# A change to a kernel

A Trainium2 kernel in Tile. Each change is traced through the code before it is run; then its result is given, and at the end why.

## The inputs

From the reference program:

~~~python
D_MODEL = 1024
BATCH = 1
SEQ = 256
DEPTH = 1
ATTN_HEADS = 8
ATTN_WIDTH = D_MODEL // 2
ATTN_HEAD_DIM = ATTN_WIDTH // ATTN_HEADS
MLSTM_HEADS = 4
MLSTM_WIDTH = D_MODEL - ATTN_WIDTH
MLSTM_HEAD_DIM = MLSTM_WIDTH // MLSTM_HEADS
IN_COLS = 3 * ATTN_WIDTH + 2 * MLSTM_WIDTH
CONV_WIDTH = 4
MLSTM_CHUNK = 64
MOBA_BLOCK = 256
MOBA_TOPK = 3
MOBA_QCHUNK = 32
D_FF = ((8 * D_MODEL // 3 + 127) // 128) * 128
N_MOD = 9
EPS = 1e-6
kernel_name = 'hymba_moba_mlstm_macaron_adaln'
_first_inputs = setup_inputs
_narrow_inputs = setup_inputs
~~~

The reference program's inputs, by name, type and shape:

~~~text
x: float32 [1, 256, 1024]
c: float32 [1, 1024]
w_ada: float32 [1, 1024, 9216]
b_ada: float32 [1, 9216]
ffn1_norm: float32 [1, 1024]
ffn1_w_gate: float32 [1, 1024, 2816]
ffn1_w_up: float32 [1, 1024, 2816]
ffn1_w_down: float32 [1, 2816, 1024]
mix_norm: float32 [1, 1024]
w_in: float32 [1, 1024, 2560]
conv_w: float32 [1, 4, 512]
conv_b: float32 [1, 512]
w_q_m: float32 [1, 4, 128, 128]
w_k_m: float32 [1, 4, 128, 128]
w_v_m: float32 [1, 4, 128, 128]
w_if: float32 [1, 1536, 8]
b_if: float32 [1, 8]
mlstm_norm: float32 [1, 512]
mlstm_skip: float32 [1, 512]
attn_norm: float32 [1, 512]
w_out: float32 [1, 1024, 1024]
ffn2_norm: float32 [1, 1024]
ffn2_w_gate: float32 [1, 1024, 2816]
ffn2_w_up: float32 [1, 1024, 2816]
ffn2_w_down: float32 [1, 2816, 1024]
final_norm: float32 [1024]
~~~

## The kernel

This version passes the check below. Parts that the changes do not touch are left out, as marked.

~~~python
from contextlib import ExitStack
import numpy as np
import concourse.bass as bass
import concourse.tile as tile
from concourse import mybir
from concourse._compat import with_exitstack
from concourse.masks import make_identity
F32 = mybir.dt.float32
F32R = mybir.dt.float32r
BF16 = mybir.dt.bfloat16
AF = mybir.ActivationFunctionType
ALU = mybir.AluOpType
AX = mybir.AxisListType
P = 128
T = 256
D = 1024
ND = 8
NF = 22
NFA = (8, 0, 3)
W = T + 2
NH = 4
AH = 8
EPS = 1e-6
# ... lines 24 to 31 left out
C_MN = 124
C_SK = 128
C_AN = 132
C_BIF = 136
NSM = 137
@with_exitstack
def layer(ctx: ExitStack, tc: tile.TileContext, i, out: bass.AP):
    nc = tc.nc
    act, dve, pool, pe, sp = nc.scalar, nc.vector, nc.gpsimd, nc.tensor, nc.sync
    cst = ctx.enter_context(tc.tile_pool(name="cst", bufs=1))
    wp = ctx.enter_context(tc.tile_pool(name="wp", bufs=1))
    tmp = ctx.enter_context(tc.tile_pool(name="tmp", bufs=3))
    psp = ctx.enter_context(tc.tile_pool(name="psp", bufs=1, space=bass.MemoryType.PSUM))
    cnt = [0]
# ... lines 46 to 52 stand in the diff
        return tmp.tile([P, T], dt, tag=tag, name=nm(tag), bufs=bufs)
    def as32(ap):
        return ap.bitcast(F32)
    def const(shape, dt, name):
        return cst.tile(shape, dt, tag=name, name=name)
    def dma(out, in_):
        return tc.keep_in_program_order(sp.dma_start(out, in_))
    def tables(name):
        tc.keep_in_program_order(act.preload_act_table_set(name))
    c_row = wp.tile([1, D], F32, tag="ada", name="c_row", bufs=3)
    x_sb = const([P, ND, T], F32, "x")
    sm = const([P, NSM], F32, "sm")
    dma(c_row, i["c"])
    dma(x_sb[:, 0:4], i["x"][:, 0:4])
    dma(x_sb[:, 4:8], i["x"][:, 4:8])
    dma(sm, i["small"])
    eps_t = const([P, 1], F32, "eps")
    dve.memset(eps_t, EPS)
    tables("natural_log_exp_and_others")
# ... lines 72 to 75 left out
    ident = const([P, P], F32, "ident")
    make_identity(nc, ident)
    pw = bank("a")
    for _ in range(5):
        pe.matmul(pw[:, 0:P], ident, ident, start=True, stop=True)
    c_bc = const([P, D], F32, "c_bc")
    for k in range(2):
        pc = bank("m")
        pe.matmul(pc, ones_1, c_row[:, k * 512:(k + 1) * 512], start=True, stop=True)
        act.activation(c_bc[:, k * 512:(k + 1) * 512], pc, AF.Copy)
# ... lines 86 to 91 left out
    maskt = const([P, T], F32, "maskt")
    pool.memset(maskt, 0.0)
    pool.affine_select(out=maskt, in_=maskt, compare_op=ALU.is_ge, fill=NEG, base=0,
                       pattern=[[1, T]], channel_multiplier=-1)
    ohc = const([P, NH, NH], F32, "ohc")
    pool.memset(ohc, 0.0)
    for h in range(NH):
        pool.memset(ohc[:, h, h:h + 1], 1.0)
    oh32 = const([36, NH, P], F32, "oh32")
    pool.memset(oh32, 0.0)
    for base in (0, 32):
        pool.affine_select(out=oh32, in_=oh32, compare_op=ALU.not_equal, fill=1.0, base=base,
                           pattern=[[1, NH], [0, P]], channel_multiplier=-1)
# ... lines 105 to 128 stand in the diff
        return hi[:, b0:b0 + n], lo[:, b0:b0 + n]
    def mm3(ps, w, b0, xh, xl, start, stop):
        hi, lo = part(w, b0, P)
        pe.matmul(ps, hi, xh, start=start, stop=False, skip_group_check=True)
        pe.matmul(ps, lo, xh, start=False, stop=False, skip_group_check=True)
        pe.matmul(ps, hi, xl, start=False, stop=stop, skip_group_check=True)
    mod = const([P, 72], F32, "mod")
    b1 = const([P, 72], F32, "b1")
    dve.tensor_scalar(b1, sm[:, 0:72], 1.0, None, ALU.add)
    gs = [const([P, ND], F32, f"gs{k}") for k in range(3)]
    sh = [const([P, ND], F32, f"sh{k}") for k in range(3)]
    gt = [const([P, ND], F32, f"gt{k}") for k in range(3)]
    NCOL = [C_N1, C_N2, C_N3]
    def ada(col, on_pool=False):
        t = wp.tile([P, D], F32, tag="ada", name=nm("ada"), bufs=3)
        dma(t, i["ada"][col])
        if on_pool:
            pr = wp.tile([P, D], F32, tag="prod", name=nm("prod"), bufs=1)
            pool.tensor_tensor(pr, t, c_bc, ALU.mult)
            junk = wp.tile([P, D], BF16, tag="junk2", name=nm("junk"), bufs=1)
            act.activation(junk, pr, AF.Copy, accum_out=mod[:, col:col + 1])
        else:
            junk = wp.tile([P, D], BF16, tag="junk", name=nm("junk"), bufs=1)
            dve.scalar_tensor_tensor(junk, t, 1.0, c_bc, ALU.mult, ALU.mult,
                                     accum_out=mod[:, col:col + 1])
    def ada_norm_fin(k, a, b):
        s0 = 24 * k
        dve.tensor_tensor(sh[k][:, a:b], mod[:, s0 + a:s0 + b], sm[:, s0 + a:s0 + b], ALU.add)
        t = tmp.tile([P, ND], F32, tag="fin", name=nm("fin"), bufs=2)
        dve.tensor_tensor(t[:, a:b], mod[:, s0 + 8 + a:s0 + 8 + b], b1[:, s0 + 8 + a:s0 + 8 + b], ALU.add)
        dve.tensor_tensor(gs[k][:, a:b], t[:, a:b], sm[:, NCOL[k] + a:NCOL[k] + b], ALU.mult)
    def ada_gate_fin(k):
        s0 = 24 * k + 16
        dve.tensor_tensor(gt[k], mod[:, s0:s0 + 8], b1[:, s0:s0 + 8], ALU.add)
        if k != 1:
            dve.tensor_scalar(gt[k], gt[k], 0.5, None, ALU.mult)
    def norm_jobs(k, on_pool=False):
        r = [lambda c=c: ada(24 * k + c, on_pool or c % 2) for c in range(16)]
        return r + [lambda: ada_norm_fin(k, 0, 8)]
    def gate_jobs(k, on_pool=False):
        r = [lambda c=c: ada(24 * k + 16 + c, on_pool or c % 2) for c in range(8)]
        return r + [lambda: ada_gate_fin(k)]
    def newton(r0, v, shape, tag):
        q = tmp.tile(shape, F32, tag="nw" + tag, name=nm("nw"), bufs=1)
        dve.scalar_tensor_tensor(q, r0, -0.5, r0, ALU.mult, ALU.mult)
        dve.tensor_tensor(q, q, v, ALU.mult)
        dve.scalar_tensor_tensor(r0, q, 1.5, r0, ALU.add, ALU.mult)
    def rstd_of(parts, scale=1.0, tag="m", pre=True):
        ps = bank(tag)[:, 0:T]
        for n, s in enumerate(parts):
            pe.matmul(ps, ones_m, s, start=(n == 0), stop=(n == len(parts) - 1))
        v = t256("rv", bufs=1)
        dve.tensor_scalar(v, ps, scale, EPS, ALU.mult, ALU.add)
        r = t256("rr", bufs=2)
        l = t256("rl", bufs=1)
        if pre:
            tables("natural_log_exp_and_others")
        act.activation(l, ps, AF.Ln, bias=eps_t, scale=scale)
        act.activation(r, l, AF.Exp, scale=-0.5)
        newton(r, v, [P, T], "x")
        return r
    hh = const([P, ND, W], F32R, "hh")
    hl = const([P, ND, W], F32R, "hl")
    def norm_h(k, d, r):
        t = t256("ht")
        dve.scalar_tensor_tensor(t, x_sb[:, d], gs[k][:, d:d + 1], r, ALU.mult, ALU.mult)
        act.activation(hh[:, d, 0:T], t, AF.Identity, bias=sh[k][:, d:d + 1])
        dve.scalar_tensor_tensor(hl[:, d, 0:T], t, sh[k][:, d:d + 1], as32(hh[:, d, 0:T]), ALU.add, ALU.subtract)
    def pre_h(k, d):
        act.activation(hh[:, d, 0:T], x_sb[:, d], AF.Copy, scale=gs[k][:, d:d + 1])
        dve.scalar_tensor_tensor(hl[:, d, 0:T], x_sb[:, d], gs[k][:, d:d + 1], as32(hh[:, d, 0:T]),
                                 ALU.mult, ALU.subtract)
    def pre_shift(k):
        for c in range(2):
            act.activation(hh[:, :, T + c], sh[k], AF.Copy)
            dve.tensor_tensor(hl[:, :, T + c], sh[k], as32(hh[:, :, T + c]), ALU.subtract)
    def hilo(hi, lo, src):
        act.activation(hi, src, AF.Copy)
        dve.tensor_tensor(lo, src, as32(hi), ALU.subtract)
    acc = const([P, T], F32, "acc")
    def add_sq(d, eng):
        s = t256("sq", bufs=3)
        act.activation(s, x_sb[:, d], AF.Square)
        if d == 0:
            eng.tensor_copy(acc, s)
        elif d < ND - 1:
            eng.tensor_tensor(acc, acc, s, ALU.add)
        return s
    def residual(d, ps, g, k):
        dve.scalar_tensor_tensor(x_sb[:, d], ps, g[:, d:d + 1], x_sb[:, d], ALU.mult, ALU.add)
        if k is None:
            s = add_sq(d, pool)
            pool.tensor_scalar(fin_u[0][:, d], x_sb[:, d], sm[:, C_NF + d:C_NF + d + 1], None, ALU.mult)
            return s
        if d == ND - 1:
# ... lines 224 to 230 left out
    def finish(gh, gl, ft, g, u):
        s = t256("sl")
        act.activation(s, g, AF.Silu)
        m = t256("gm")
        dve.tensor_tensor(m, s, u, ALU.mult)
        hilo(gh[:, ft], gl[:, ft], m)
    def finish_pre(gh, gl, ft, g, u, r):
        c = tmp.tile([P, 1], F32, tag="col", name=nm("col"), bufs=3)
        act.activation(c, g[:, T:T + 1], AF.Copy)
        t = t256("ht")
        dve.tensor_tensor(t, r, g[:, 0:T], ALU.mult)
        s = t256("sl")
        act.activation(s, t, AF.Silu, bias=c)
        t2 = t256("ht")
        dve.tensor_tensor(t2, r, u[:, 0:T], ALU.mult)
# ... lines 246 to 268 stand in the diff
                            mm3(ps[ft][:, g * T:(g + 1) * T], w, b0, hh[:, d, 0:T], hl[:, d, 0:T],
# ... lines 270 to 290 stand in the diff
                pb = bank(ring[ft % 8])
                for d in range(ND):
                    for g in range(2):
                        b0 = (d * 2 + g) * P
# ... lines 295 to 300 stand in the diff
            for d in range(ND):
                pd = bank(ring[d % 8])
# ... lines 303 to 310 stand in the diff
    nxt_sq = [None]
    def sider(jobs, n):
        def side():
            for _ in range(n):
                if jobs:
                    jobs.pop(0)()
        return side
    sqs = []
    for d in range(ND):
        s = t256("sq", bufs=3) if d % 2 else t256("gm")
        if d % 2:
            dve.tensor_tensor(s, x_sb[:, d], x_sb[:, d], ALU.mult)
        else:
# ... lines 324 to 340 stand in the diff
                sp.dma_start(out[:, d - 1:d + 1], u[:, d - 1:d + 1])
# ... lines 342 to 401 stand in the diff
        dve.tensor_tensor(t, r, px[h][:, 0:T], ALU.mult)
        act.activation(xm[:, h, 3:T + 3], t, AF.Identity, bias=col)
        cv = t256("gm")
        cw = C_CW + h * 4
        act.activation(cv, xm[:, h, 0:T], AF.Identity, bias=sm[:, C_CB + h:C_CB + h + 1], scale=sm[:, cw:cw + 1])
# ... lines 407 to 525 stand in the diff
            pe.matmul(ps[e][:, T:384], ident_b, maskq, start=False, stop=True, skip_group_check=True)
        mx = tmp.tile([P, 4], F32, tag="mx", name=nm("mx"), bufs=2)
        for e in range(2):
# ... lines 529 to 535 stand in the diff
            act.activation(pr[:, e, 0:P], ps[e][:, 0:P], AF.Exp, bias=mx[:, e:e + 1], scale=sc,
                           accum_out=su[:, e:e + 1])
            act.activation(pr[:, e, P:384], ps[e][:, P:384], AF.Exp, bias=mx[:, 2 + e:3 + e], scale=sc,
                           accum_out=su[:, 2 + e:3 + e])
        dve.reciprocal(ri, su)
# ... lines 541 to 549 stand in the diff
            for s in range(2):
                ss = slice(s * P, (s + 1) * P)
                o = pb[:, s * T:(s + 1) * T]
# ... lines 553 to 635 stand in the diff
                mm3(po[d // 2][:, (d % 2) * T:(d % 2 + 1) * T], w, (k2 * 8 + d) * P, mh[:, k, 0:T], ml[:, k, 0:T],
                    start=(n == 0 and k2 == 0 and d % 2 == 0), stop=(n == 3 and k2 == 1))
    side(99)
    L["pre_shift"](2)
    for d in range(8):
        nxt_sq[0] = residual(d, po[d // 2][:, (d % 2) * T:(d % 2 + 1) * T], L["gt"][1], 2)
def _pack(a):
    f = np.float32
    def c(x):
        return np.ascontiguousarray(x)
    def cols(v):
        return v.reshape(-1, P).T
    r = {}
    r["x"] = c(a["x"][0].T.reshape(ND, P, T).transpose(1, 0, 2))
    r["c"] = c(a["c"].reshape(1, D))
    r["ada"] = c(a["w_ada"][0].T.reshape(72, P, D))
    sm = np.zeros((P, NSM), f)
    sm[:, 0:72] = cols(a["b_ada"][0])
    sm[:, C_N1:C_N1 + 8] = cols(a["ffn1_norm"][0])
    sm[:, C_N2:C_N2 + 8] = cols(a["mix_norm"][0])
    sm[:, C_N3:C_N3 + 8] = cols(a["ffn2_norm"][0])
    sm[:, C_NF:C_NF + 8] = cols(a["final_norm"])
    sm[:, C_CW:C_CW + 16] = a["conv_w"][0].reshape(4, NH, P).transpose(2, 1, 0).reshape(P, 16)
    sm[:, C_CB:C_CB + 4] = cols(a["conv_b"][0])
    sm[:, C_MN:C_MN + 4] = cols(a["mlstm_norm"][0])
    sm[:, C_SK:C_SK + 4] = cols(a["mlstm_skip"][0])
    sm[:, C_AN:C_AN + 4] = cols(a["attn_norm"][0])
    sm[0:4, C_BIF] = a["b_if"][0][0:4]
    sm[32:36, C_BIF] = a["b_if"][0][4:8]
    r["small"] = sm
    for n, k, nfa, per in (("1", "ffn1", NFA[0], 1), ("2", "ffn2", NFA[2], 2)):
        gu = np.stack([a[f"{k}_w_gate"][0], a[f"{k}_w_up"][0]])
        gu = gu.reshape(2, ND, P, NF, P)
        ga = gu[:, :, :, :nfa].transpose(1, 2, 3, 0, 4).reshape(ND // per, per, P, nfa * 2 * P)
        r["guA" + n] = c(ga.transpose(0, 2, 1, 3).reshape(ND // per, P, -1))
        r["guB" + n] = c(gu[:, :, :, nfa:].transpose(3, 2, 1, 0, 4).reshape(NF - nfa, P, 2048))
        dn = a[f"{k}_w_down"][0].reshape(NF, P, ND, P).transpose(2, 0, 1, 3)
        r["dn" + n] = c(dn.reshape(11, 16, P, P).transpose(0, 2, 1, 3).reshape(11, P, 2048))
    wi = a["w_in"][0].reshape(ND, P, 20, P)
    def kouter(w):
        return c(w.reshape(2, 4, P, 512).transpose(0, 2, 1, 3).reshape(2, P, 2048))
    r["wqk"] = c(np.stack([wi[:, :, 0:4], wi[:, :, 4:8]]).transpose(3, 2, 1, 0, 4).reshape(4, P, 2048))
    r["wv"] = c(wi[:, :, 8:12].reshape(ND, P, 2, T).transpose(2, 1, 0, 3).reshape(2, P, 2048))
    r["wxm"] = kouter(wi[:, :, 12:16])
    r["wz"] = c(wi[:, :, 16:20].reshape(ND, P, 2, 2, P).transpose(2, 1, 0, 3, 4).reshape(2, P, 2048))
# ... lines 681 to 688 stand in the diff
    wif[:, :, 32:36] = w[:, :, 4:8]
    r["wif"] = wif
    return r
def kernel(**inputs):
    import concourse.bacc as bacc
    from concourse.bass_utils import run_bass_kernel_spmd
    arrays = _pack({k: np.asarray(v) for k, v in inputs.items()})
    nc = bacc.Bacc("TRN2", target_bir_lowering=False, num_devices=1)
    ins = {k: nc.dram_tensor("in_" + k, v.shape, mybir.dt.from_np(v.dtype), kind="ExternalInput").ap()
           for k, v in arrays.items()}
    out = nc.dram_tensor("out", (P, ND, T), F32, kind="ExternalOutput").ap()
    with tile.TileContext(nc) as tc:
# ... lines 701 to 703 left out
    return np.ascontiguousarray(o.transpose(2, 1, 0).reshape(1, T, D))
TC={'schedule_with_timeline_sim':True}
~~~

## The check

Each version is built for the chip and then run in the instruction-level simulator with its race detector on. The run must end, and the outputs must be finite and agree with the reference within bounds. A version can fail by a data race, a semaphore race, a deadlock, NaN or inf, wrong values, a read of memory that it has not written, or a refusal by the build. The simulator fills memory that was never written with NaN and refuses most reads of bytes that still belong to an earlier tile. Tile gives a tile its slot at its first write; tiles of one tag take their slots in the order in which the code first writes them, while other ready work may be reordered; a deadlock over slots is found when the kernel is built.

## Change 1, to the kernel above

~~~diff
--- before.py
+++ after.py
@@ -46,7 +46,7 @@
     def nm(s):
         cnt[0] += 1
         return f"{s}_{cnt[0]}"
-    BANKS = {"b": 2, "m": 3, "a": 3}
+    BANKS = {"b": 2, "m": 2, "a": 4}
     def bank(tag):
         return psp.tile([P, 512], F32, tag=tag, name=nm("ps" + tag), bufs=BANKS[tag])
     def t256(tag="t", dt=F32, bufs=2):
@@ -105,24 +105,48 @@
     ohr = const([36, NH, P], F32R, "ohr")
     dve.tensor_copy(ohr, oh32)
     SP = 1024
-    def load(src, cuts=1):
-        n = src.shape[-1]
-        raw = wp.tile([P, 2048], F32, tag="raw", name=nm("raw"), bufs=4)
-        for k in range(cuts):
-            dma(raw[:, k * n // cuts:(k + 1) * n // cuts], src[:, k * n // cuts:(k + 1) * n // cuts])
-        return raw[:, 0:n]
-    def split(raw):
-        parts = []
-        n = raw.shape[-1]
-        for b in range(0, n, SP):
-            m = min(SP, n - b)
-            hi = wp.tile([P, SP], F32R, tag="whi", name=nm("whi"), bufs=5)
-            lo = wp.tile([P, SP], F32R, tag="wlo", name=nm("wlo"), bufs=5)
-            src = raw[:, b:b + m]
-            act.activation(hi[:, 0:m], src, AF.Copy)
-            dve.tensor_tensor(lo[:, 0:m], src, as32(hi[:, 0:m]), ALU.subtract)
-            parts.append((hi, lo))
-        return parts
+    chunks = [i["guA1"][d] for d in range(ND)]
+    chunks += [i["guB1"][n] for n in range(NF - NFA[0])]
+    chunks += [i["dn1"][n] for n in range(11)]
+    chunks += [i["wxm"][n] for n in range(2)] + [i["wz"][n] for n in range(2)]
+    chunks += [i["wqk"][0], i["wqk"][1], i["wv"][0], i["wqk"][2], i["wqk"][3], i["wv"][1]]
+    chunks += [i["wout"][n] for n in (2, 3, 0, 1)]
+    chunks += [i["guA2"][n] for n in range(4)]
+    chunks += [i["guB2"][n] for n in range(NF - NFA[2])]
+    chunks += [i["dn2"][n] for n in range(11)]
+    raws, parts, used = [], [], [0]
+    def raw_tile():
+        return wp.tile([P, 2048], F32, tag="raw", name=nm("raw"), bufs=4)
+    def load_to(n):
+        while len(raws) <= min(n, len(chunks) - 1):
+            src = chunks[len(raws)]
+            n1 = src.shape[-1]
+            raw = raw_tile()[:, 0:n1]
+            cuts = 1 if raws else 2
+            for k in range(cuts):
+                sl = slice(k * n1 // cuts, (k + 1) * n1 // cuts)
+                dma(raw[:, sl], src[:, sl])
+            raws.append(raw)
+    def split_to(n):
+        while len(parts) <= min(n, len(chunks) - 1):
+            raw = raws[len(parts)]
+            n1 = raw.shape[-1]
+            w = []
+            for b in range(0, n1, SP):
+                m = min(SP, n1 - b)
+                hi = wp.tile([P, SP], F32R, tag="whi", name=nm("whi"), bufs=5)
+                lo = wp.tile([P, SP], F32R, tag="wlo", name=nm("wlo"), bufs=5)
+                src = raw[:, b:b + m]
+                act.activation(hi[:, 0:m], src, AF.Copy)
+                dve.tensor_tensor(lo[:, 0:m], src, as32(hi[:, 0:m]), ALU.subtract)
+                w.append((hi, lo))
+            parts.append(w)
+    def weights(ahead=3):
+        n = used[0]
+        used[0] += 1
+        load_to(n + ahead)
+        split_to(n + 1)
+        return parts[n]
     def part(w, b0, n):
         hi, lo = w[b0 // SP]
         b0 %= SP
@@ -246,23 +270,29 @@
         m = t256("gm")
         dve.scalar_tensor_tensor(m, t2, u[:, T:T + 1], s, ALU.add, ALU.mult)
         hilo(gh[:, ft], gl[:, ft], m)
-    ring = ["b", "m", "a", "b", "m", "a", "m", "a"]
-    def ffn(k, src, side, nxt):
-        guA, guB, dn = src
+    ring = ["b", "m", "a", "a", "b", "m", "a", "a"]
+    def ffn(k, side, nxt):
         nfa = NFA[k]
         with tc.tile_pool(name=f"g{k}", bufs=1) as gp:
             gh = gp.tile([P, NF, T], F32R, name=f"gh{k}")
             gl = gp.tile([P, NF, T], F32R, name=f"gl{k}")
             if k == 0:
-                ps = [bank(t) for t in ring]
-                r = r1
-                for d in range(ND):
+                def prep(d):
                     ada(d, d > 0)
                     ada(8 + d)
-                    raw = load(guA[d], 2 if d == 0 else 1)
+                    load_to(d)
                     ada_norm_fin(0, d, d + 1)
-                    norm_h(k, d, r)
-                    w = split(raw)
+                    norm_h(k, d, r1)
+                    split_to(d)
+                ps = [bank(t) for t in ring]
+                prep(0)
+                for d in range(ND):
+                    if d + 1 < ND:
+                        prep(d + 1)
+                        w = parts[d]
+                        used[0] += 1
+                    else:
+                        w = weights(1)
                     for ft in range(nfa):
                         for g in range(2):
                             b0 = (ft * 2 + g) * P
@@ -270,21 +300,22 @@
                                 start=(d == 0 and g == 0), stop=(d == ND - 1))
                 late = [lambda ft=ft: finish(gh, gl, ft, ps[ft][:, 0:T], ps[ft][:, T:2 * T]) for ft in range(nfa)]
             else:
-                ps = [bank(t) for t in ("a", "a", "a", "m", "b", "b")]
+                ps = [bank(t) for t in ("a", "a", "a", "a", "b", "b")]
                 for d in range(ND):
                     if d % 2 == 0:
-                        w = split(load(guA[d // 2]))
+                        w = weights()
                     for n in range(6):
                         mm3(ps[n][:, 0:W], w, (d % 2 * 6 + n) * P, hh[:, d], hl[:, d],
                             start=(d == 0), stop=(d == ND - 1))
-                r = rstd_of([acc, nxt_sq[0]])
+                    if d == 1:
+                        r = rstd_of([acc, nxt_sq[0]])
                 for d in range(ND):
                     norm_h(k, d, r)
                 late = [lambda ft=ft: finish_pre(gh, gl, ft, ps[2 * ft], ps[2 * ft + 1], r) for ft in range(nfa)]
             for ft in range(nfa, NF):
                 if late:
                     late.pop(0)()
-                w = split(load(guB[ft - nfa]))
+                w = weights()
                 if late:
                     late.pop(0)()
                 side()
@@ -295,6 +326,7 @@
                         mm3(pb[:, g * T:(g + 1) * T], w, b0, hh[:, d, 0:T], hl[:, d, 0:T],
                             start=(d == 0 and g == 0), stop=(d == ND - 1))
                 finish(gh, gl, ft, pb[:, 0:T], pb[:, T:2 * T])
+            tables("natural_log_exp_and_others")
             if nxt is not None:
                 pre_shift(nxt)
             w = None
@@ -303,8 +335,8 @@
                 for ft in range(NF):
                     b = d * NF + ft
                     if b % 16 == 0:
+                        w = weights()
                         side()
-                        w = split(load(dn[b // 16]))
                     mm3(pd[:, 0:T], w, (b % 16) * P, gh[:, ft], gl[:, ft],
                         start=(ft == 0), stop=(ft == NF - 1))
                 nxt_sq[0] = residual(d, pd[:, 0:T], gt[k], nxt)
@@ -324,17 +356,26 @@
             act.activation(s, x_sb[:, d], AF.Square)
         sqs.append(s)
     r1 = rstd_of(sqs, pre=False)
-    jobs = gate_jobs(0) + norm_jobs(1) + gate_jobs(1)
-    ffn(0, (i["guA1"], i["guB1"], i["dn1"]), sider(jobs, 2), 1)
-    while jobs:
-        jobs.pop(0)()
+    jobs = norm_jobs(1) + gate_jobs(0) + gate_jobs(1) + norm_jobs(2)
+    ffn(0, sider(jobs, 2), 1)
+    px = [bank(t) for t in ("b", "b", "a", "a")]
+    for c in range(2):
+        w = weights()
+        for d4 in range(4):
+            d = c * 4 + d4
+            for h in range(NH):
+                mm3(px[h][:, 0:W], w, d4 * 512 + h * P, hh[:, d], hl[:, d], start=(d == 0), stop=(d == 7))
+            if d == 1:
+                r = rstd_of([acc, nxt_sq[0]], pre=False)
+    for d in range(ND):
+        norm_h(1, d, r)
     with tc.tile_pool(name="mix", bufs=1) as mp:
         mixer(tc, nc, i, mp, locals())
     with tc.tile_pool(name="fin", bufs=1) as fp:
         u = fin_u[0] = fp.tile([P, ND, T], F32, name="u_out")
         jobs = gate_jobs(2)
-        ffn(2, (i["guA2"], i["guB2"], i["dn2"]), sider(jobs, 1), None)
-        r = rstd_of([acc, nxt_sq[0]])
+        ffn(2, sider(jobs, 1), None)
+        r = rstd_of([acc, nxt_sq[0]], pre=False)
         for d in range(ND):
             (pool if d in (2, 5) else dve).tensor_tensor(u[:, d], u[:, d], r, ALU.mult)
             if d % 2 == 1:
@@ -342,60 +383,65 @@
 def mixer(tc, nc, i, mp, L):
     act, dve, pool, pe, sp = nc.scalar, nc.vector, nc.gpsimd, nc.tensor, nc.sync
     nm, bank, t256, as32, dma = L["nm"], L["bank"], L["t256"], L["as32"], L["dma"]
-    load, split, part, mm3, hilo = L["load"], L["split"], L["part"], L["mm3"], L["hilo"]
+    weights, part, mm3, hilo = L["weights"], L["part"], L["mm3"], L["hilo"]
     sm, hh, hl, tmp, eps_t = L["sm"], L["hh"], L["hl"], L["tmp"], L["eps_t"]
-    norm_h, residual, newton, rstd_of = L["norm_h"], L["residual"], L["newton"], L["rstd_of"]
+    residual, newton, rstd_of, tables = L["residual"], L["newton"], L["rstd_of"], L["tables"]
     ident, ident_b, maskq, maskt, ohc, ohr = (L[k] for k in ("ident", "ident_b", "maskq", "maskt", "ohc", "ohr"))
-    acc, nxt_sq = L["acc"], L["nxt_sq"]
-    def mt(shape, name, dt=F32, tag=None, bufs=1):
-        return mp.tile(shape, dt, name=nm(name), tag=tag or name, bufs=bufs)
-    raws = [load(i["wxm"][c]) for c in range(2)]
-    wT = mt([P, 12, P], "wT", tag="B")
-    dma(wT, i["wmT"])
-    wv = mt([P, NH, P], "wv")
-    dma(wv, i["wv_m"])
-    wif = mt([P, 12, 40], "wif")
-    dma(wif, i["wif"])
-    r = rstd_of([acc, nxt_sq[0]])
-    px = [bank(t) for t in ("b", "b", "a", "a")]
-    for c in range(2):
-        w = split(raws[c])
-        for d4 in range(4):
-            d = c * 4 + d4
-            for h in range(NH):
-                mm3(px[h][:, 0:W], w, d4 * 512 + h * P, hh[:, d], hl[:, d], start=(d == 0), stop=(d == 7))
-    for d in range(ND):
-        norm_h(1, d, r)
-    jobs = L["norm_jobs"](2, True)
+    nxt_sq, r, px, acc2 = L["nxt_sq"], L["r"], L["px"], L["acc"]
+    jobs = L["jobs"]
     def side(n):
         for _ in range(n):
             if jobs:
                 jobs.pop(0)()
-    pg = bank("m")
-    for h in range(NH):
-        pe.matmul(pg[:, h * 40:(h + 1) * 40], wT[:, h], wif[:, h * 3], start=(h == 0), stop=False,
-                  skip_group_check=True)
-        pe.matmul(pg[:, h * 40:(h + 1) * 40], wT[:, 4 + h], wif[:, h * 3 + 1], start=False, stop=True,
-                  skip_group_check=True)
-        pe.matmul(pg[:, 160 + h * 40:160 + (h + 1) * 40], wT[:, 8 + h], wif[:, h * 3 + 2], start=False,
-                  stop=True, skip_group_check=True)
-    wg = mt([P, 8, 40], "wg")
-    act.activation(wg, pg[:, 0:320], AF.Copy)
-    pqk = bank("m")
-    for h in range(NH):
-        pe.matmul(pqk[:, h * P:(h + 1) * P], wT[:, h], wT[:, 4 + h], start=(h == 0), stop=(h == NH - 1),
-                  skip_group_check=True)
-    wqk = mt([P, NH, P], "wqk")
-    act.activation(wqk, pqk, AF.Copy, scale=float(P) ** -0.5)
-    vmean = mt([P, NH], "vmean")
-    dve.tensor_reduce(vmean, wv, AX.X, ALU.add)
-    dve.tensor_scalar(vmean, vmean, 1.0 / P, None, ALU.mult)
-    for h in range(NH):
-        dve.tensor_scalar(wv[:, h], wv[:, h], vmean[:, h:h + 1], None, ALU.subtract)
+    def mt(shape, name, dt=F32, tag=None, bufs=1):
+        return mp.tile(shape, dt, name=nm(name), tag=tag or name, bufs=bufs)
+    def pairs(dst, fn):
+        w = weights()
+        pb = bank("b")
+        for d in range(8):
+            for g in range(2):
+                b0 = (d * 2 + g) * P
+                mm3(pb[:, g * T:(g + 1) * T], w, b0, hh[:, d, 0:T], hl[:, d, 0:T],
+                    start=(d == 0 and g == 0), stop=(d == 7))
+            if d == 3:
+                yield
+        for g in range(2):
+            act.activation(dst[g], pb[:, g * T:(g + 1) * T], fn)
+        yield
+    wTv = L["raw_tile"]()
+    dma(wTv, i["wm"])
+    wT = wTv[:, 0:1536].rearrange("p (n e) -> p n e", e=P)
+    wv0 = wTv[:, 1536:2048].rearrange("p (n e) -> p n e", e=P)
+    wif = tmp.tile([P, 12, 40], F32, tag="wif", name="wif", bufs=1)
+    dma(wif, i["wif"])
+    wfold = mt([P, 1344], "wfold", tag="cn")
+    wg = wfold[:, 0:320].rearrange("p (n c) -> p n c", c=40)
+    wqk = wfold[:, 320:832].rearrange("p (n c) -> p n c", c=P)
+    wv = wfold[:, 832:1344].rearrange("p (n c) -> p n c", c=P)
+    def fold():
+        pg = bank("m")
+        for h in range(NH):
+            pe.matmul(pg[:, h * 40:(h + 1) * 40], wT[:, h], wif[:, h * 3], start=(h == 0), stop=False,
+                      skip_group_check=True)
+            pe.matmul(pg[:, h * 40:(h + 1) * 40], wT[:, 4 + h], wif[:, h * 3 + 1], start=False, stop=True,
+                      skip_group_check=True)
+            pe.matmul(pg[:, 160 + h * 40:160 + (h + 1) * 40], wT[:, 8 + h], wif[:, h * 3 + 2], start=False,
+                      stop=True, skip_group_check=True)
+        act.activation(wfold[:, 0:320], pg[:, 0:320], AF.Copy)
+        pqk = bank("m")
+        for h in range(NH):
+            pe.matmul(pqk[:, h * P:(h + 1) * P], wT[:, h], wT[:, 4 + h], start=(h == 0), stop=(h == NH - 1),
+                      skip_group_check=True)
+        act.activation(wfold[:, 320:832], pqk, AF.Copy, scale=float(P) ** -0.5)
+        vmean = mt([P, NH], "vmean")
+        dve.tensor_reduce(vmean, wv0, AX.X, ALU.add)
+        dve.tensor_scalar(vmean, vmean, 1.0 / P, None, ALU.mult)
+        for h in range(NH):
+            dve.tensor_scalar(wv[:, h], wv0[:, h], vmean[:, h:h + 1], None, ALU.subtract)
     xm = mt([P, NH, T + 3], "xm", tag="A")
     dve.memset(xm[:, :, 0:3], 0.0)
     xc = mt([P, NH, T], "xc")
-    for h in range(NH):
+    def conv(h):
         col = tmp.tile([P, 1], F32, tag="col", name=nm("col"), bufs=3)
         act.activation(col, px[h][:, T:T + 1], AF.Copy)
         t = t256("ht")
@@ -407,119 +453,144 @@
         for k in range(1, 4):
             dve.scalar_tensor_tensor(cv, xm[:, h, k:k + T], sm[:, cw + k:cw + k + 1], cv, ALU.mult, ALU.add)
         act.activation(xc[:, h], cv, AF.Silu)
-    pgt = bank("m")
-    for h in range(NH):
-        pe.matmul(pgt[0:40, 0:T], wg[:, 4 + h], xm[:, h, 3:T + 3], start=(h == 0), stop=False,
-                  skip_group_check=True)
-        pe.matmul(pgt[0:40, 0:T], wg[:, h], xc[:, h], start=False, stop=(h == NH - 1), skip_group_check=True)
-    gi = mt([NH, T], "gi", tag="R0")
-    gf = mt([NH, T], "gf", tag="R1")
-    act.activation(gf, pgt[32:36, 0:T], AF.Identity, bias=sm[32:36, C_BIF:C_BIF + 1])
-    act.activation(gi, pgt[0:4, 0:T], AF.Identity, bias=sm[0:4, C_BIF:C_BIF + 1])
-    ee = mt([NH, T], "ee", tag="R2")
-    dve.scalar_tensor_tensor(ee, gf, -1.0, gf, ALU.mult, ALU.min)
-    act.activation(ee, ee, AF.Exp)
-    u1 = mt([NH, T], "u1", tag="R3")
-    dve.tensor_scalar(u1, ee, 1.0, None, ALU.add)
-    lg = mt([NH, T], "lg", tag="R4")
-    act.activation(lg, u1, AF.Ln)
-    dve.scalar_tensor_tensor(u1, u1, -1.0, ee, ALU.add, ALU.subtract)
-    dve.tensor_tensor(lg, lg, u1, ALU.subtract)
-    dve.scalar_tensor_tensor(gf, gf, 0.0, lg, ALU.min, ALU.subtract)
-    F = mt([NH, T], "F", tag="R2")
-    dve.tensor_tensor_scan(F, gf, gf, 0.0, ALU.add, ALU.bypass)
-    na = mt([NH, T], "na", tag="R3")
-    dve.tensor_tensor(na, F, gi, ALU.subtract)
-    nM = mt([NH, T], "nM", tag="R4")
-    dve.tensor_tensor_scan(nM, na, na, 0.0, ALU.min, ALU.bypass)
-    em = mt([NH, T], "em", tag="R1")
-    dve.tensor_tensor(em, nM, F, ALU.subtract)
-    act.activation(em, em, AF.Exp)
+    vm = mt([P, 2, NH, P], "vm")
+    def m_values():
+        for s in range(2):
+            pv = bank("m")
+            for h in range(NH):
+                pe.matmul(pv[:, h * P:(h + 1) * P], xm[:, h, 3 + s * P:3 + (s + 1) * P], wv[:, h],
+                          start=(h == 0), stop=(h == NH - 1), skip_group_check=True)
+            act.activation(vm[:, s], pv, AF.Copy)
+    qk = mt([P, NH, T], "qk")
+    def m_queries():
+        for h2 in range(2):
+            pq = bank("m")
+            for h in (2 * h2, 2 * h2 + 1):
+                pe.matmul(pq[:, h % 2 * T:(h % 2 + 1) * T], wqk[:, h], xc[:, h], start=(h % 2 == 0), stop=True,
+                          skip_group_check=True)
+            act.activation(qk[:, 2 * h2:2 * h2 + 2], pq, AF.Copy)
     rows = mt([36, T], "rows", F32R)
     dve.tensor_scalar(rows, maskt[0:36], 0.0, None, ALU.mult)
     def spread(src):
         act.activation(rows[0:4], src, AF.Copy)
         dve.tensor_tensor(rows[32:36], src, as32(rows[0:4]), ALU.subtract)
-    pa = bank("m")
-    for s in range(2):
-        pe.matmul(pa[:, s * 4:s * 4 + 4], na[:, s * P:(s + 1) * P], ident[0:4, 0:4], start=(s == 0), stop=(s == 1),
+    st = {}
+    def gates():
+        pgt = bank("m")
+        for h in range(NH):
+            pe.matmul(pgt[0:40, 0:T], wg[:, 4 + h], xm[:, h, 3:T + 3], start=(h == 0), stop=False,
+                      skip_group_check=True)
+            pe.matmul(pgt[0:40, 0:T], wg[:, h], xc[:, h], start=False, stop=(h == NH - 1), skip_group_check=True)
+        gi = mt([NH, T], "gi", tag="R0")
+        gf = mt([NH, T], "gf", tag="R1")
+        act.activation(gf, pgt[32:36, 0:T], AF.Identity, bias=sm[32:36, C_BIF:C_BIF + 1])
+        tables("natural_log_exp_and_others")
+        act.activation(gi, pgt[0:4, 0:T], AF.Identity, bias=sm[0:4, C_BIF:C_BIF + 1])
+        ee = mt([NH, T], "ee", tag="R2")
+        dve.scalar_tensor_tensor(ee, gf, -1.0, gf, ALU.mult, ALU.min)
+        act.activation(ee, ee, AF.Exp)
+        u1 = mt([NH, T], "u1", tag="R3")
+        dve.tensor_scalar(u1, ee, 1.0, None, ALU.add)
+        lg = mt([NH, T], "lg", tag="R4")
+        act.activation(lg, u1, AF.Ln)
+        dve.scalar_tensor_tensor(u1, u1, -1.0, ee, ALU.add, ALU.subtract)
+        dve.scalar_tensor_tensor(gf, gf, 0.0, u1, ALU.min, ALU.add)
+        dve.tensor_tensor(gf, gf, lg, ALU.subtract)
+        F = mt([NH, T], "F", tag="R2")
+        dve.tensor_tensor_scan(F, gf, gf, 0.0, ALU.add, ALU.bypass)
+        na = st["na"] = mt([NH, T], "na", tag="R3")
+        dve.tensor_tensor(na, F, gi, ALU.subtract)
+        nM = mt([NH, T], "nM", tag="R4")
+        dve.tensor_tensor_scan(nM, na, na, 0.0, ALU.min, ALU.bypass)
+        spread(nM)
+        em = st["em"] = mt([NH, T], "em", tag="R1")
+        dve.tensor_tensor(em, nM, F, ALU.subtract)
+        act.activation(em, em, AF.Exp)
+    nac = mt([P, 8], "nac")
+    wE = [mt([P, 384], f"wE{h}") for h in range(NH)]
+    def decays():
+        na = st["na"]
+        pa = bank("m")
+        for s in range(2):
+            pe.matmul(pa[:, s * 4:s * 4 + 4], na[:, s * P:(s + 1) * P], ident[0:4, 0:4], start=(s == 0),
+                      stop=(s == 1), skip_group_check=True)
+        dve.tensor_copy(nac, pa[:, 0:8])
+        for h2 in range(2):
+            pM = bank("m")
+            for h in (2 * h2, 2 * h2 + 1):
+                pe.matmul(pM[:, h % 2 * T:(h % 2 + 1) * T], ohr[:, h], rows, start=(h % 2 == 0), stop=True,
+                          skip_group_check=True)
+            for h in (2 * h2, 2 * h2 + 1):
+                for s in range(2):
+                    n = T - s * P
+                    dve.scalar_tensor_tensor(wE[h][:, s * T:s * T + n],
+                                             pM[:, h % 2 * T + s * P:(h % 2 + 1) * T],
+                                             nac[:, s * 4 + h:s * 4 + h + 1], maskt[:, 0:n], ALU.subtract, ALU.min)
+                act.activation(wE[h], wE[h], AF.Exp)
+    cn = mt([P, NH, T], "cn")
+    def m_scores(h):
+        pS = bank("m")
+        pe.matmul(pS[:, 0:T], xc[:, h, 0:P], qk[:, h], start=True, stop=False, skip_group_check=True)
+        pe.matmul(pS[:, T:384], xc[:, h, P:T], qk[:, h, P:T], start=False, stop=True, skip_group_check=True)
+        dve.tensor_tensor(wE[h], wE[h], pS[:, 0:384], ALU.mult)
+    def m_sums(h):
+        if h == 0:
+            st["prow"] = bank("a")
+        prow = st["prow"]
+        pn = bank("m")
+        pe.matmul(pn[:, 0:T], vm[:, 0, h], wE[h][:, 0:T], start=True, stop=False, skip_group_check=True)
+        pe.matmul(pn[:, P:T], vm[:, 1, h], wE[h][:, T:384], start=False, stop=True, skip_group_check=True)
+        pe.matmul(prow[0:4, 0:T], ohc[:, h], wE[h][:, 0:T], start=(h == 0), stop=False, skip_group_check=True)
+        pe.matmul(prow[0:4, P:T], ohc[:, h], wE[h][:, T:384], start=False, stop=(h == NH - 1),
                   skip_group_check=True)
-    nac = mt([P, 8], "nac")
-    dve.tensor_copy(nac, pa[:, 0:8])
-    spread(nM)
-    vm = mt([P, 2, NH, P], "vm")
-    for s in range(2):
-        pv = bank("m")
-        for h in range(NH):
-            pe.matmul(pv[:, h * P:(h + 1) * P], xm[:, h, 3 + s * P:3 + (s + 1) * P], wv[:, h],
-                      start=(h == 0), stop=(h == NH - 1), skip_group_check=True)
-        act.activation(vm[:, s], pv, AF.Copy)
-    prow = bank("m")
-    cn = mt([P, NH, T], "cn")
-    for h in range(NH):
-        pq = bank("m")
-        pe.matmul(pq[:, 0:T], wqk[:, h], xc[:, h], start=True, stop=False, skip_group_check=True)
-        pe.matmul(pq[:, T:2 * T], ohr[:, h], rows, start=False, stop=True, skip_group_check=True)
-        qk = t256("qk")
-        act.activation(qk, pq[:, 0:T], AF.Copy)
-        wE = mt([P, 384], "wE", bufs=2)
-        for s in range(2):
-            n = T - s * P
-            dve.scalar_tensor_tensor(wE[:, s * T:s * T + n], pq[:, T + s * P:2 * T], nac[:, s * 4 + h:s * 4 + h + 1],
-                                     maskt[:, 0:n], ALU.subtract, ALU.min)
-        act.activation(wE, wE, AF.Exp)
-        pS = bank("m")
-        pe.matmul(pS[:, 0:T], xc[:, h, 0:P], qk, start=True, stop=False, skip_group_check=True)
-        pe.matmul(pS[:, T:384], xc[:, h, P:T], qk[:, P:T], start=False, stop=True, skip_group_check=True)
-        dve.tensor_tensor(wE, wE, pS[:, 0:384], ALU.mult)
-        pn = bank("m")
-        pe.matmul(pn[:, 0:T], vm[:, 0, h], wE[:, 0:T], start=True, stop=False, skip_group_check=True)
-        pe.matmul(pn[:, P:T], vm[:, 1, h], wE[:, T:384], start=False, stop=True, skip_group_check=True)
-        pe.matmul(prow[0:4, 0:T], ohc[:, h], wE[:, 0:T], start=(h == 0), stop=False, skip_group_check=True)
-        pe.matmul(prow[0:4, P:T], ohc[:, h], wE[:, T:384], start=False, stop=(h == NH - 1), skip_group_check=True)
         act.activation(cn[:, h], pn[:, 0:T], AF.Copy)
-        s = t256("sq", bufs=3)
-        act.activation(s, pn[:, 0:T], AF.Square)
-        pe.matmul(prow[0:4, T:2 * T], ohc[:, h], s, start=False, stop=(h == NH - 1), skip_group_check=True)
-    dd = mt([NH, T], "dd", tag="R2")
-    dve.tensor_copy(dd, prow[0:4, 0:T])
-    dve.scalar_tensor_tensor(dd, dd, -1.0, dd, ALU.mult, ALU.max)
-    dve.tensor_tensor(dd, dd, em, ALU.max)
-    rd = mt([NH, T], "rd", tag="R0")
-    dve.reciprocal(rd, dd)
-    vv = mt([NH, T], "vv", tag="R2")
-    dve.scalar_tensor_tensor(vv, prow[0:4, T:2 * T], 1.0 / P, rd, ALU.mult, ALU.mult)
-    dve.tensor_tensor(vv, vv, rd, ALU.mult)
-    dve.tensor_scalar(vv, vv, EPS, None, ALU.add)
-    rs = mt([NH, T], "rs", tag="R1")
-    act.activation(rs, vv, AF.Ln)
-    act.activation(rs, rs, AF.Exp, scale=-0.5)
-    newton(rs, vv, [NH, T], "r")
-    dve.tensor_tensor(rs, rs, rd, ALU.mult)
-    spread(rs)
+        s = st["sq", h] = t256("sq", bufs=3)
+        act.activation(s, cn[:, h], AF.Square)
+    def m_vars(h):
+        pe.matmul(st["prow"][0:4, T:2 * T], ohc[:, h], st["sq", h], start=False, stop=(h == NH - 1),
+                  skip_group_check=True)
+    def m_factors():
+        prow, em = st["prow"], st["em"]
+        dd = mt([NH, T], "dd", tag="R2")
+        dve.tensor_copy(dd, prow[0:4, 0:T])
+        dve.scalar_tensor_tensor(dd, dd, -1.0, dd, ALU.mult, ALU.max)
+        dve.tensor_tensor(dd, dd, em, ALU.max)
+        rd = mt([NH, T], "rd", tag="R0")
+        dve.reciprocal(rd, dd)
+        vv = mt([NH, T], "vv", tag="R2")
+        dve.scalar_tensor_tensor(vv, prow[0:4, T:2 * T], 1.0 / P, rd, ALU.mult, ALU.mult)
+        dve.tensor_tensor(vv, vv, rd, ALU.mult)
+        dve.tensor_scalar(vv, vv, EPS, None, ALU.add)
+        rs = mt([NH, T], "rs", tag="R1")
+        act.activation(rs, vv, AF.Ln)
+        act.activation(rs, rs, AF.Exp, scale=-0.5)
+        newton(rs, vv, [NH, T], "r")
+        dve.tensor_tensor(rs, rs, rd, ALU.mult)
+        spread(rs)
+    mh, ml = hh, hl
+    zs = mt([P, NH, T], "zs")
+    def m_out(h):
+        t1 = t256("ht")
+        dve.scalar_tensor_tensor(t1, cn[:, h], sm[:, C_MN + h:C_MN + h + 1], zs[:, h], ALU.mult, ALU.mult)
+        t2 = t256("gm")
+        dve.scalar_tensor_tensor(t2, xc[:, h], sm[:, C_SK + h:C_SK + h + 1], zs[:, h], ALU.mult, ALU.mult)
+        pb = bank("m")
+        pe.matmul(pb[:, 0:T], ohr[:, h], rows, start=True, stop=True)
+        dve.tensor_tensor(t1, t1, pb[:, 0:T], ALU.mult)
+        dve.tensor_tensor(t1, t1, t2, ALU.add)
+        hilo(mh[:, 4 + h, 0:T], ml[:, 4 + h, 0:T], t1)
     sc = 64 ** -0.5
-    qa = mt([P, 4, T], "qa", tag="B")
+    qa = mt([P, 4, T], "qa")
     ka = mt([P, 4, T], "ka")
     va = mt([P, 2, 512], "va")
     oa = mt([P, 4, T + 3], "oa", tag="A")
-    prs = {}
-    def qk_pair(j):
-        w = split(load(i["wqk"][j]))
-        pb = bank("b")
-        for d in range(8):
-            for g in range(2):
-                b0 = (d * 2 + g) * P
-                mm3(pb[:, g * T:(g + 1) * T], w, b0, hh[:, d, 0:T], hl[:, d, 0:T],
-                    start=(d == 0 and g == 0), stop=(d == 7))
-        act.activation(qa[:, j], pb[:, 0:T], AF.Copy)
-        act.activation(ka[:, j], pb[:, T:2 * T], AF.Copy)
     def scores(j):
         ps = [bank("a"), bank("a")]
         for e in range(2):
-            rows = slice(e * 64, e * 64 + 64)
-            pe.matmul(ps[e][:, 0:P], qa[rows, j, 0:P], ka[rows, j, 0:P], start=True, stop=False,
+            rw = slice(e * 64, e * 64 + 64)
+            pe.matmul(ps[e][:, 0:P], qa[rw, j, 0:P], ka[rw, j, 0:P], start=True, stop=False,
                       skip_group_check=True)
-            pe.matmul(ps[e][:, P:384], qa[rows, j, P:T], ka[rows, j], start=False, stop=False,
+            pe.matmul(ps[e][:, P:384], qa[rw, j, P:T], ka[rw, j], start=False, stop=False,
                       skip_group_check=True)
         for e in range(2):
             pe.matmul(ps[e][:, 0:P], ident_b, maskq, start=False, stop=True, skip_group_check=True)
@@ -529,7 +600,7 @@
             dve.tensor_reduce(mx[:, e:e + 1], ps[e][:, 0:P], AX.X, ALU.max, negate=True)
             dve.tensor_reduce(mx[:, 2 + e:3 + e], ps[e][:, P:384], AX.X, ALU.max, negate=True)
         dve.tensor_scalar(mx, mx, sc, None, ALU.mult)
-        pr = mt([P, 2, 384], "pr", bufs=2)
+        pr = st["pr", j] = mt([P, 2, 384], "pr", bufs=2)
         su = tmp.tile([P, 4], F32, tag="su", name=nm("su"), bufs=2)
         ri = tmp.tile([P, 4], F32, tag="ri", name=nm("ri"), bufs=2)
         for e in range(2):
@@ -541,9 +612,8 @@
         for e in range(2):
             dve.tensor_scalar(pr[:, e, 0:P], pr[:, e, 0:P], ri[:, e:e + 1], None, ALU.mult)
             dve.tensor_scalar(pr[:, e, P:384], pr[:, e, P:384], ri[:, 2 + e:3 + e], None, ALU.mult)
-        prs[j] = pr
     def values(c):
-        w = split(load(i["wv"][c]))
+        w = weights()
         pb = bank("b")
         for d in range(8):
             hi, lo = part(w, d * T, T)
@@ -553,83 +623,99 @@
                 pe.matmul(o, hh[:, d, ss], hi, start=(d == 0 and s == 0), stop=False, skip_group_check=True)
                 pe.matmul(o, hh[:, d, ss], lo, start=False, stop=False, skip_group_check=True)
                 pe.matmul(o, hl[:, d, ss], hi, start=False, stop=(d == 7), skip_group_check=True)
+            if d == 3:
+                yield
         act.activation(va[:, :, c * T:(c + 1) * T], pb.rearrange("p (s c) -> p s c", s=2), AF.Copy)
-    def weigh(j):
-        pr = prs[j]
-        po = bank("b")
+        yield
+    def turn(j):
         for e in range(2):
-            h = j * 2 + e
-            rows = slice(e * 64, e * 64 + 64)
             pt = bank("a")
             for b in range(3):
-                pe.transpose(pt[:, b * P:(b + 1) * P], pr[:, e, b * P:(b + 1) * P], ident)
-            pT = mt([P, 384], "pT", bufs=2)
+                pe.transpose(pt[:, b * P:(b + 1) * P], st["pr", j][:, e, b * P:(b + 1) * P], ident)
+            pT = st["pT", e] = mt([P, 384], "pT", bufs=2)
             act.activation(pT, pt[:, 0:384], AF.Copy)
-            vs = slice(h * 64, h * 64 + 64)
-            pe.matmul(po[rows, 0:T], va[:, 0, vs], pT[:, 0:T], start=True, stop=False, skip_group_check=True)
-            pe.matmul(po[rows, P:T], va[:, 1, vs], pT[:, T:384], start=False, stop=True, skip_group_check=True)
+    def weigh(j):
+        po = bank("a")
+        for e in range(2):
+            pT = st["pT", e]
+            rw = slice(e * 64, e * 64 + 64)
+            vs = slice(j * P + e * 64, j * P + e * 64 + 64)
+            pe.matmul(po[rw, 0:T], va[:, 0, vs], pT[:, 0:T], start=True, stop=False, skip_group_check=True)
+            pe.matmul(po[rw, P:T], va[:, 1, vs], pT[:, T:384], start=False, stop=True, skip_group_check=True)
         act.activation(oa[:, j, 0:T], po[:, 0:T], AF.Copy)
-    zs = mt([P, NH, T], "zs")
-    def z_pair(j):
-        w = split(load(i["wz"][j]))
-        pb = bank("b")
-        for d in range(8):
-            for g in range(2):
-                b0 = (d * 2 + g) * P
-                mm3(pb[:, g * T:(g + 1) * T], w, b0, hh[:, d, 0:T], hl[:, d, 0:T],
-                    start=(d == 0 and g == 0), stop=(d == 7))
-        act.activation(zs[:, 2 * j:2 * j + 2], pb, AF.Silu)
-    qk_pair(0)
-    side(2)
-    scores(0)
-    qk_pair(1)
-    side(2)
-    scores(1)
-    values(0)
-    side(2)
-    weigh(0)
-    qk_pair(2)
-    side(2)
-    scores(2)
-    values(1)
-    side(2)
-    weigh(1)
-    qk_pair(3)
-    side(2)
-    scores(3)
-    z_pair(0)
-    side(2)
-    weigh(2)
-    z_pair(1)
-    side(9)
-    weigh(3)
-    mh, ml = hh, hl
-    for h in range(NH):
-        t1 = t256("ht")
-        dve.scalar_tensor_tensor(t1, cn[:, h], sm[:, C_MN + h:C_MN + h + 1], zs[:, h], ALU.mult, ALU.mult)
-        t2 = t256("gm")
-        dve.scalar_tensor_tensor(t2, xc[:, h], sm[:, C_SK + h:C_SK + h + 1], zs[:, h], ALU.mult, ALU.mult)
-        pb = bank("m")
-        pe.matmul(pb[:, 0:T], ohr[:, h], rows, start=True, stop=True)
-        dve.tensor_tensor(t1, t1, pb[:, 0:T], ALU.mult)
-        dve.tensor_tensor(t1, t1, t2, ALU.add)
-        hilo(mh[:, 4 + h, 0:T], ml[:, 4 + h, 0:T], t1)
-    acc2 = mt([P, T], "acc2")
-    for j in range(4):
-        s = t256("sq", bufs=3)
+        s = st["osq"] = t256("sq", bufs=3)
         act.activation(s, oa[:, j, 0:T], AF.Square)
         if j == 0:
             pool.tensor_copy(acc2, s)
         elif j < 3:
             pool.tensor_tensor(acc2, acc2, s, ALU.add)
-    r2 = rstd_of([acc2, s], 2.0, "a")
-    for j in range(4):
-        t1 = t256("ht")
-        dve.scalar_tensor_tensor(t1, oa[:, j, 0:T], sm[:, C_AN + j:C_AN + j + 1], r2, ALU.mult, ALU.mult)
-        hilo(mh[:, j, 0:T], ml[:, j, 0:T], t1)
+    def a_out():
+        r2 = rstd_of([acc2, st["osq"]], 2.0, "m", pre=False)
+        for j in range(4):
+            t1 = t256("ht")
+            dve.scalar_tensor_tensor(t1, oa[:, j, 0:T], sm[:, C_AN + j:C_AN + j + 1], r2, ALU.mult, ALU.mult)
+            hilo(mh[:, j, 0:T], ml[:, j, 0:T], t1)
+    g = [pairs([zs[:, 2 * j], zs[:, 2 * j + 1]], AF.Silu) for j in range(2)]
+    for h in range(NH):
+        next(g[h // 2])
+        conv(h)
+        if h == 1:
+            fold()
+    m_values()
+    gates()
+    m_queries()
+    g = pairs([qa[:, 0], ka[:, 0]], AF.Copy)
+    next(g)
+    next(g)
+    side(2)
+    g = pairs([qa[:, 1], ka[:, 1]], AF.Copy)
+    next(g)
+    scores(0)
+    decays()
+    next(g)
+    g = values(0)
+    m_scores(0)
+    next(g)
+    scores(1)
+    m_sums(0)
+    m_scores(1)
+    next(g)
+    turn(0)
+    m_sums(1)
+    g = pairs([qa[:, 2], ka[:, 2]], AF.Copy)
+    next(g)
+    weigh(0)
+    m_scores(2)
+    m_vars(0)
+    next(g)
+    turn(1)
+    m_sums(2)
+    m_scores(3)
+    m_vars(1)
+    g = pairs([qa[:, 3], ka[:, 3]], AF.Copy)
+    next(g)
+    weigh(1)
+    scores(2)
+    m_sums(3)
+    m_vars(2)
+    next(g)
+    g = values(1)
+    m_vars(3)
+    m_factors()
+    next(g)
+    scores(3)
+    turn(2)
+    next(g)
+    for h in range(NH):
+        m_out(h)
+    weigh(2)
+    turn(3)
     po = [bank(t) for t in ("b", "b", "m", "m")]
     for n, c in enumerate((2, 3, 0, 1)):
-        w = split(load(i["wout"][c]))
+        if n == 1:
+            weigh(3)
+            a_out()
+        w = weights()
         for k2 in range(2):
             k = c * 2 + k2
             for d in range(8):
@@ -681,8 +767,7 @@
     r["wout"] = c(a["w_out"][0].reshape(4, 2, P, D).transpose(0, 2, 1, 3).reshape(4, P, 2048))
     q, k, v = a["w_q_m"][0], a["w_k_m"][0], a["w_v_m"][0]
     wm = np.concatenate([q.transpose(0, 2, 1), k.transpose(0, 2, 1), v.transpose(0, 2, 1)])
-    r["wmT"] = c(wm.transpose(1, 0, 2))
-    r["wv_m"] = c(v.transpose(1, 0, 2))
+    r["wm"] = c(np.concatenate([wm, v]).transpose(1, 0, 2).reshape(P, 2048))
     wif = np.zeros((P, 12, 40), f)
     w = a["w_if"][0].reshape(12, P, 8).transpose(1, 0, 2)
     wif[:, :, 0:4] = w[:, :, 0:4]
~~~

### Trace

1. Hunks in order.
 - `BANKS`: "m" goes from 3 to 2 and "a" from 3 to 4; the total stays 8.
 - `load`/`split` become `chunks`, `load_to`, `split_to` and `weights`, over tags "raw" (4), "whi" and "wlo" (5 each).
 - `ffn`: new `ring`; `prep(d)` runs one step ahead; for k=2 the accumulators are a,a,a,a,b,b and `rstd_of` moves to d == 1; `tables(...)` is added before the down projection.
 - `layer`: jobs are reordered, and `px`, its matmuls and `norm_h(1, d, r)` move ahead of the mixer.
 - `mixer`: `wTv` is a "raw" tile, `wfold` shares tag "cn", and the work is cut into functions and generators interleaved by hand. `prow` and `po` of `weigh` move to "a". `acc2` becomes `acc`. `a_out` calls `rstd_of` with tag "m" inside the `po` loop.
 - `_pack`: `wm` joins q, k, v transposes and v, 16·128 = 2048 columns.

2. Do the weight tags hold? `weights()` at n runs `load_to(n + 3)`, then `split_to(n + 1)`. Before the split, unsplit raws are n+1, n+2, n+3: three of four. Parts of n and n+1 are four of five "whi". With `prep(1)` before d=0, parts 0 and 1 are four. At d=7, `weights(1)` takes n=7 and splits 8. Chunk counts: 8+14+11 = 33, so wxm are 33–34, wz 35–36, and qkv follows in the order the mixer calls it. In the mixer `wTv` is a fourth live raw: at n=35, raws 36, 37, 38 and `wTv` make exactly four, since 35 was split at n=34. `fold()` reads `wTv` last at h=1. The lookahead fits.

3. Are the modulation columns ready in time? `jobs` has 17+9+9+17 = 52 entries, two per `side()`. The 14 phase-B trips run 28, covering norm 1 (17) and gate 0 (to 26) before `pre_shift(1)` and the first residual. The 11 down-projection trips bring 50, and the mixer's `side(2)` runs the last two. Gate 2 needs 9 of its 19 phase-B calls. Every producer precedes its reader.

4. FFN banks. For k=0, `ring` holds 2 b, 2 m and 4 a, exactly the counts. At ft=8 the `late` calls free ring[0] (b) and ring[1] (m) before `bank("b")`; at ft=10 entries 2 and 3 (a) are already free. For k=2, `ps` uses 4 a and 2 b, and the `rstd_of` at d == 1 takes an idle m. At ft=3 the two `finish_pre` calls free all four a's before `bank("a")`. Nothing blocks here.

5. `px` takes b,b,a,a. The first `next(g[h // 2])` asks for `bank("b")` while px[0] and px[1] hold both, and px[0] is read in `conv(0)`, later in the code. Is this a cycle? `conv(0)` uses only ACT and DVE on `px[0]`, `r` and its own tiles; it needs nothing from the pair's matmuls. That work can be reordered ahead of the waiting matmul, px[0] is released, and the pair proceeds. No cycle.

6. Shared tag "cn": `wfold` is read as `wv`, `wg` and `wqk` in `m_values`, `gates` and `m_queries`; `cn` is first written in `m_sums(0)`, after all three. Tag "A": `xm` is last read in `m_values` and `gates`, before `oa` in `weigh(0)`. R tags: `na` takes R3 after u1's last read in `gf`, `nM` takes R4 after lg's, and `em` takes R1 after the scan reads `gf`. The softplus algebra is unchanged: min(gf,0)+u1−lg. These all hold.

7. `prow` on "a": held from `m_sums(0)` to `m_factors`, leaving three. `scores` needs two at once, `turn` one at a time, `weigh` one. The only `start=True` is at h == 0; `m_vars` then finds clear bits in columns T..2T and overwrites, as the Trainium skill's PSUM page describes for later groups on disjoint columns. The "sq" tag peaks at three with `m_vars` freeing in turn. Sound.

8. The output loop. `po = [bank(t) for t in ("b", "b", "m", "m")]` uses both m slots. At n=0 (c=2) the matmul `mm3(po[d // 2][:, (d % 2) * T:...` writes po[2] first at d=4 and po[3] at d=6. At n == 1 the code runs `weigh(3)` and then `a_out()`, whose first line is `r2 = rstd_of([acc2, st["osq"]], 2.0, "m", pre=False)`. That calls `bank("m")`, a third m tile, first written by `pe.matmul(ps, ones_m, s, ...)`. The limit is `BANKS["m"]` = 2. Can po[2] or po[3] be released before this?

9. Follow it. po[2] and po[3] are read only by `residual(d, po[d // 2]...)` for d = 4..7, after the loop. Those reads need the matmuls to finish through `stop=(n == 3 and k2 == 1)`. With c in (2, 3, 0, 1), n=2 reads `mh[:, 0]` and `mh[:, 1]`, and n=3 reads `mh[:, 2]` and `mh[:, 3]`. `a_out` writes those four slices by `hilo(mh[:, j, 0:T], ...)` from t1, computed with `r2`, and `r2` comes from the bank that is waiting. So: `ps` waits for an m slot; the slot waits for residual; residual waits for n=2 and n=3; those wait for `hilo`; `hilo` waits for `ps`.

10. Could reordering save it, as in step 5? Tiles of tag "m" get slots in code order of first writes: po[2], po[3], then `ps`. The `ps` write cannot overtake po's, and here the release truly depends on the waiting write. Earlier m tiles (`m_out`'s pb) are released and do not change the count. The old code called `rstd_of([acc2, s], 2.0, "a")` before `po` was written, so it never met this. The cycle has no way out on any schedule.

11. Remaining places. `acc2` as `acc`: `rstd_of` reads the old acc at the px stage, `weigh(0)` overwrites it, and `a_out` reads it before `add_sq` rewrites it. `wT` and `wv0` are slices 0:1536 and 1536:2048 of `wTv`, matching the order q, k, v transposed, then v. Table loading for `pre=False` calls is not decided by the printed lines.

12. Weighing: the only fault found is the "m" slot cycle of steps 8–10, certain on every schedule. It should surface while the kernel is built, before any value is computed, so the forecast is a deadlock.

Verdict before the run: it deadlocks (chance of passing: 3 in 100).

### Result

The version deadlocked.

~~~text
DeadlockException: Deadlock detected!
Tile psm_660_3917 (needed by I-3918, InstMatmult from kernel.py::203) is waiting for a slot of tag 'm' of pool 'psp' (bufs=2); all of that tag's slots are held by psm_651_3849, psm_652_3850.
Tile whi_682_4068 (needed by I-4070, InstActivation from kernel.py::140) is waiting for a slot of tag 'whi' of pool 'wp' (bufs=5); all of that tag's slots are held by whi_670_3948, whi_672_3952, whi_675_4006, whi_677_4010, whi_680_4064.
If the tiles on a line above must be live at the same time, raise bufs= for their tag or give some of them another tag.
  line 785, in kernel: with tile.TileContext(nc) as tc:
~~~

## Trying a fix

Steps 8 to 10 found this fault. psm_660_3917 is the `rstd_of` bank of `a_out`; psm_651_3849 and psm_652_3850 are po[2] and po[3]. The whi line is a consequence: n=2 matmuls blocked by the cycle keep whi_670_3948 from whi_682_4068. The reduction needs an idle "a" bank.

~~~diff
--- before.py
+++ after.py
@@ -651,5 +651,5 @@
             pool.tensor_tensor(acc2, acc2, s, ALU.add)
     def a_out():
-        r2 = rstd_of([acc2, st["osq"]], 2.0, "m", pre=False)
+        r2 = rstd_of([acc2, st["osq"]], 2.0, "a", pre=False)
         for j in range(4):
             t1 = t256("ht")
~~~

At `a_out`, `prow` has been released by `m_factors`, and the tiles of `scores`, `turn` and `weigh` release without needing `r2`, so one of four "a" slots comes free. No other `bank` call stands between `po` and its residuals. The bank total stays 8 and the arithmetic is unchanged. The remaining risk is a fault in the second FFN or wrong values, hidden so far because the build stopped; the counts recounted there hold. Chance of passing: 88 in 100.

The patched version passed the check.

The run confirms that the tag "a" bank closes the deadlock and that the check finds nothing after it; the patched version was not run on a chip. The patch cures the fault: it gives this one `rstd_of` call back the tag "a" that it had before the change, and keeps the rest of the change, the later place of the call included. One sentence of the forecast is false: "No other `bank` call stands between `po` and its residuals". `weigh(3)` calls `bank("a")` there, but its slot is released without `r2`.

## Why change 1 failed

The rule that decides the case is slots per tag against tiles live at once, with a cycle wherever the release of every held slot needs the result of the waiting tile. It comes from the code and the message. Before the change the attention norm took its bank from tag "a", and its call stood ahead of the first write of `po`, so it waited on no accumulator slot.

On a chip. The build stops while the instructions are being ordered, so no program exists and nothing reaches a chip.

The trace in hindsight. Steps 8 to 10 decided it, and they hold: `po` keeps both "m" slots, `a_out` asks for a third, and the release depends on `r2`. The patched version passed with only the tag of that call changed, which bears them out.

The table loading that step 11 left open did not make the patched version fail the check; the result settles nothing more about it.

To carry over. When a change moves work between the first write and the last read of tiles that hold slots, or changes a tag or its count, count the slots of each tag still held there. Where a request finds its tag full, check whether releasing every held slot needs, directly or through other work, the result of that request.
